# A change to a kernel

A Trainium2 kernel in raw Bass. Each change is traced through the code before it is run; then its result is given, and at the end why.

## The inputs

From the reference program:

~~~python
D_MODEL = 1024
BATCH = 1
SEQ = 1024
DEPTH = 1
N_MIXERS = 2
EPS = 1e-6
GDN_QK_HEADS = 8
GDN_V_HEADS = 16
GDN_HEAD_DIM = 128
GDN_CONV = 4
GDN_CHUNK = 64
GDN_QK_W = GDN_QK_HEADS * GDN_HEAD_DIM
GDN_V_W = GDN_V_HEADS * GDN_HEAD_DIM
GDN_CONV_W = 2 * GDN_QK_W + GDN_V_W
GDN_IN = GDN_CONV_W + GDN_V_W + 2 * GDN_V_HEADS
NSA_HEADS = 16
NSA_GROUPS = 4
NSA_HPG = NSA_HEADS // NSA_GROUPS
NSA_HEAD_DIM = 64
NSA_CMP_LEN = 32
NSA_CMP_STRIDE = 16
NSA_SLC_LEN = 64
NSA_TOP_K = 8
NSA_WINDOW = 512
NSA_QBLOCK = 128
NSA_Q_W = NSA_HEADS * NSA_HEAD_DIM
NSA_KV_W = NSA_GROUPS * NSA_HEAD_DIM
NSA_IN = 2 * NSA_Q_W + 6 * NSA_KV_W + 3 * NSA_HEADS
REL_BUCKETS = 32
REL_MAX_DIST = 128
NEG_INF = -1e30
N_HEADS_A = 4
HEAD_DIM_A = 64
W_A = N_HEADS_A * 2 * HEAD_DIM_A
N_HEADS_B = 4
HEAD_DIM_B = D_MODEL // 8
W_B = N_HEADS_B * HEAD_DIM_B
CONV_W = 4
Q_BLOCK = 128
MLSTM_CHUNK = 64
N_IN = 4 * W_A + 5 * W_B + 2 * N_HEADS_B + 2 * D_MODEL
_drawn_inputs = setup_inputs
def setup_inputs(seed=0):
    out = dict(first_inputs(seed))
    for name, value in second_inputs(seed + 1).items():
        if name != "x":
            out[name + "_2"] = value
    return out
def setup_inputs(seed=0):
    import zlib
    import numpy as np
    out = dict(_drawn_inputs(seed))
    spreads = {}
    factors = {'ada_b': 3.06}
    for name, (base, spread) in spreads.items():
        noise = np.random.default_rng([zlib.crc32(name.encode()), seed]).standard_normal(out[name].shape)
        drawn = base * np.exp(spread * noise) if base else spread * noise
        out[name] = jnp.asarray(drawn.astype(out[name].dtype))
    for name, factor in factors.items():
        out[name] = (out[name] * factor).astype(out[name].dtype)
    return out
~~~

## The kernel

This version passes the check below. Parts that the changes do not touch are left out, as marked.

~~~python
from contextlib import ExitStack
import numpy as np
import concourse.bass as bass
from concourse import mybir
F32 = mybir.dt.float32
F32R = mybir.dt.float32r
ALU = mybir.AluOpType
ACT = mybir.ActivationFunctionType
AX = mybir.AxisListType.X
P = 128
D = 1024
T = 1024
KD = D // P
NT = T // P
HALF = 512
EPS = 1e-6
QK_HEADS = 8
V_HEADS = 16
DH = 128
BLK = 32
NB = P // BLK
LANES = NT * 2 * NB
LANE_STEPS = 8
HA, DA = 4, 64
HB = 4
TAPS = 4
NEG = -1.0e30
EXP_LN = "natural_log_exp_and_others"
def bc(ap, axis, n):
    ap = ap.unsqueeze(axis)
    shape = list(ap.shape)
    shape[axis] = n
    return ap.broadcast_to(shape)
def stage_norm(nc, ctx, io, keep):
    def sb(name, shape, dt=F32):
        return own.enter_context(nc.sbuf_tensor(name, shape, dt))
    own = ExitStack()
    with own:
        sem = lambda name: ctx.enter_context(nc.semaphore(name))
        RING = 4
# ... lines 41 to 52 left out
        ps_ss = [own.enter_context(nc.psum_tensor(f"ps_ss{i}", [P, HALF], F32)) for i in range(2)]
        ps_mod = own.enter_context(nc.psum_tensor("ps_mod", [P, HALF], F32))
        ps_gate = own.enter_context(nc.psum_tensor("ps_gate", [P, HALF], F32))
# ... lines 56 to 73 left out
        with nc.Block() as block:
# ... lines 75 to 89 left out
            def _(pool):
                for k in range(0, KD, 2):
                    pool.wait_ge(hi_done, k + 1)
                    nc.gpsimd.tensor_tensor(h_lo[:, k, :], h[:, k % 3, :],
                                            h_hi[:, k, :].bitcast(F32), ALU.subtract).then_inc(lo_done[0], 1)
            @block.scalar
            def _(act):
# ... lines 97 to 106 left out
                for i in range(2):
                    nc.scalar.activation(rinv[:, i * HALF:(i + 1) * HALF], ps_ss[i][:], ACT.Ln,
                                         scale=1.0 / D, bias=keep["eps"][:, 0:1]).then_inc(ln_done, 1)
                act.wait_ge(ln_done, 2)
                nc.scalar.activation(rinv[:], rinv[:], ACT.Exp, scale=-0.5).then_inc(rinv_done, 1)
                act.wait_ge(mod_done, 3)
                for k in range(KD):
# ... lines 114 to 116 left out
                    nc.scalar.activation(h[:, k % 3, :], x_sb[:, k, :], ACT.Identity,
                                         scale=gain[:, k:k + 1], bias=mod[:, k:k + 1]).then_inc(h_done, 1)
            @block.tensor
            def _(pe):
                pe.wait_ge(const_in, 32)
                for k in range(KD):
# ... lines 123 to 126 left out
                    last.then_inc(ss_done, 1)
                for part, (bank, n) in enumerate(((ps_mod, 2 * KD), (ps_gate, KD))):
                    pe.wait_ge(acc_done, 2 * KD - 1 + part)
                    for m in range(n):
# ... lines 131 to 135 left out
            def _(dve):
                def add_up(k):
                    dve.wait_ge(ada_in[k % RING], 16 * (k // RING + 1))
                    for part, cut in enumerate((slice(0, 2 * D), slice(2 * D, 3 * D))):
                        if k == 0:
                            nc.vector.tensor_scalar(acc[:, cut], ada[:, 0, cut], cond[:, 0:1], None, ALU.mult
                                                    ).then_inc(acc_done, 1)
                        else:
                            dve.wait_ge(acc_done, 2 * (k - 1) + part + 1)
                            nc.vector.scalar_tensor_tensor(acc[:, cut], ada[:, k % RING, cut], cond[:, k:k + 1],
                                                           acc[:, cut], ALU.mult, ALU.add).then_inc(acc_done, 1)
                nc.vector.memset(keep["eps"][:], EPS).then_inc(eps_set, 1)
                dve.wait_ge(cond_done, 1)
                add_up(0)
                add_up(1)
                dve.wait_ge(rinv_done, 1)
                for k in range(KD):
                    nc.vector.tensor_tensor(x_sb[:, k, :], x_sb[:, k, :], rinv[:], ALU.mult).then_inc(xn_done, 1)
                for k in range(2, KD):
                    add_up(k)
                dve.wait_ge(mod_ready, 1)
                nc.vector.tensor_tensor(mod[:], ps_mod[:, 0:2 * KD], ada_b[:, 0:2 * KD], ALU.add).then_inc(mod_done, 1)
                dve.wait_ge(mod_done, 1)
                nc.vector.tensor_scalar_add(gain[:], mod[:, KD:2 * KD], 1.0).then_inc(mod_done, 1)
                dve.wait_ge(mod_done, 2)
                nc.vector.tensor_tensor(gain[:], gain[:], g_col[:], ALU.mult).then_inc(mod_done, 1)
                for k in range(KD):
                    dve.wait_ge(h_done, k + 1)
                    nc.vector.tensor_copy(h_hi[:, k, :], h[:, k % 3, :]).then_inc(hi_done, 1)
                    if k % 2:
                        dve.wait_ge(hi_done, k + 1)
                        nc.vector.tensor_tensor(h_lo[:, k, :], h[:, k % 3, :], h_hi[:, k, :].bitcast(F32),
                                                ALU.subtract).then_inc(lo_done[1], 1)
                dve.wait_ge(mod_ready, 2)
                nc.vector.tensor_tensor(keep["gate"][:], ps_gate[:, 0:KD], ada_b[:, 2 * KD:3 * KD], ALU.add
                                        ).then_inc(mod_done, 1)
JOBS = 6
SLOTS = NT + 2
AHEAD = 10
def plan(i):
    jobs = (list(range(4)) if i < QK_HEADS else []) + (list(range(4, JOBS)) if i else [])
    slices = [("slice", j, h, k) for j in jobs for h in range(2) for k in range(KD)]
    out, behind = [], []
    sent = 0
    def finish(s):
        j, h = s[1:3]
        out.append(("evac", j, h))
        if h == 0:
            return
        if j < 4:
            for q in range(TAPS):
                behind.append((1 + q, ("tap", j, q)))
            behind.append((15, ("silu", j)))
        if j >= 4:
            out.append(("zstore", j))
        if j == 1:
            for m, (square, total, scale) in enumerate(((1, 5, 6), (7, 11, 14), (17, 21, 22), (24, 28, 31))):
                w = (m // 2, m % 2)
                behind.append((square, ("nsquare",) + w))
                behind.append((total, ("nsum",) + w))
                behind.append((scale, ("norm",) + w))
    def send(n):
        nonlocal sent, behind
        for _ in range(min(n, len(slices) - sent)):
            s = slices[sent]
            if s[2:] == (0, 1):
                out.append(("split", s[1]))
            elif s[2:] == (0, 2):
                out.append(("weights", s[1]))
            out.append(s)
            sent += 1
            behind = [(n - 1, x) for n, x in behind]
            out.extend(x for n, x in sorted(behind, key=lambda e: e[0]) if n <= 0)
            behind = [(n, x) for n, x in behind if n > 0]
            if s[3] == KD - 1:
                finish(s)
    g = i - 1
    if i == 0:
        send(2 * 2 * KD)
        out.extend([("gcols",), ("bcast", 0), ("edge", 0)])
        for b in range(4):
            for what in ("decay", "dexp"):
                out.append((what, 0, b))
                send(4)
        send(len(slices))
        return out + [x for n, x in sorted(behind, key=lambda e: e[0])]
    if i == 1:
        out.append(("reset", 0))
        send(2)
        out.append(("queries", 0))
        for b in range(4):
            out.extend([("gram", 0, b), ("grammul", 0, b)])
            send(2)
        for b in range(4):
            out.extend([("vcols", 0, b), ("kcols", 0, b), ("vmul", 0, b), ("kmul", 0, b)])
            send(1)
    ahead = i < QK_HEADS
    out.append(("lanes_in",))
    send(AHEAD - sent)
    for q in range(LANE_STEPS):
        out.append(("lane", q))
        send(4)
# ... lines 238 to 268 left out
def stage_deltanet(nc, ctx, io, keep):
    own = ExitStack()
    with own:
        def sb(name, shape, dt=F32):
            return own.enter_context(nc.sbuf_tensor(name, shape, dt))
        def ps(name):
            return own.enter_context(nc.psum_tensor(name, [P, HALF], F32))
# ... lines 276 to 280 left out
        pre = sb("pre", [P, 2, TAPS - 1 + T])
        conv_w = sb("conv_w", [P, QK_HEADS, 4, TAPS])
        qv = sb("qv", [P, 3, T])
        kT = sb("kT", [P, 2, T])
# ... lines 285 to 290 left out
        U = sb("U", [P, NT, 2, P])
        AL = sb("AL", [P, BLK, BLK])
        UL = sb("UL", [P, BLK, BLK])
        lane_tmp = sb("lane_tmp", [P, 256])
        TD = sb("TD", [P, 2 * NT, 2 * BLK])
        PM = sb("PM", [P, 2 * NT, 2 * BLK])
        nsq = PM[:].rearrange("p u t -> p (u t)")[:, 0:HALF]
        nrm = PM[:].rearrange("p u t -> p (u t)")[:, HALF:2 * HALF]
        S = sb("S", [P, 2, P])
# ... lines 300 to 316 left out
        N_IT = QK_HEADS + 1
        N_JOBS = 1 + JOBS * QK_HEADS
# ... lines 319 to 322 left out
        pad_set = sem("b_pad"); silu_done = sem("b_silu")
        nsq_done = sem("b_nsq"); nss_done = sem("b_nss"); nln = sem("b_nln"); nexp = sem("b_nexp"); nmul = sem("b_nmul")
        z_stored = sem("b_zst")
        g_act = sem("b_gact"); g_dve = sem("b_gdve"); g_pe = sem("b_gpe"); g_out = sem("b_gout")
# ... lines 327 to 333 left out
        merge_ready = sem("b_mready"); merge_act = sem("b_mact"); merge_dve = sem("b_mdve")
# ... lines 335 to 337 left out
        N_LANE = 2 * (BLK - 1)
        N_DIAG = 16 * (2 * NB - 1)
        N_ACT, N_DVE = 5, 4
        Uu = U[:].rearrange("p c a t -> p (c a) t")
        atu = at[:].rearrange("p c a t -> p (c a) t")
        TL = AL
        def job(i, j):
            return JOBS * i - 1 + j - (4 if i == QK_HEADS else 0) if i else 1 + j
        def conv_dst(i, j):
            return (qv[:, 0, :], kT[:, i % 2, :], qv[:, 1, :], qv[:, 2, :])[j]
        def slot(i, c):
            return (NT * i + c) % SLOTS
        def gams(i, b):
            return gam[:, slot(i, 2 * b):slot(i, 2 * b) + 2]
        def before(J):
            return ((J + 1) // JOBS, (J + 1) % JOBS) if J > JOBS - 2 else (0, J - 1)
        def blk(n):
            return slice(n * BLK, (n + 1) * BLK)
        def grid(bank, lo, hi, w, n0, n1):
            return bank[lo:hi, 0:(n1 - n0) * w].rearrange("p (u t) -> p u t", t=w)
        with nc.Block() as block:
            @block.sync
            def _(sp):
                def load(J):
                    if J >= 1:
                        sp.wait_ge(w_lo_done, J)
                    sp.dma_start(w_raw[:], io["w1"][J]).then_inc(w_in, 16)
# ... lines 365 to 370 left out
                for i in range(N_IT):
                    g = i - 1
                    for s in plans[i]:
# ... lines 374 to 426 left out
                        elif s[0] == "zstore":
                            J = job(i, s[1])
# ... lines 429 to 436 left out
                for q in range(2):
                    sp.wait_ge(o_stored[q], 16 * QK_HEADS * NT // 2)
            @block.gpsimd
            def _(pool):
# ... lines 441 to 443 left out
                for i in range(N_IT):
                    g = i - 1
                    for s in plans[i]:
# ... lines 447 to 465 left out
                        elif s[0] == "queries":
                            pool.wait_ge(qexp, s[1] + 1)
                            pool.wait_ge(nmul, 4 * (s[1] + 1))
                            nc.gpsimd.tensor_tensor(qd[:], qd[:], bc(qv[:, 0, :], 1, 2), ALU.mult).then_inc(qd_done, 1)
            @block.scalar
            def _(act):
                def evac(J, h, func=ACT.Copy):
                    act.wait_ge(half_done, 2 * J + h + 1)
                    nc.scalar.activation(pre[:, J % 2, TAPS - 1 + h * HALF:TAPS - 1 + (h + 1) * HALF], p_job[h][:],
                                         func).then_inc(evac_done, 1)
# ... lines 476 to 481 left out
                act.wait_ge(evac_done, 2)
                nc.scalar.activation(gt0[0:16, :], pre[0:16, 0, TAPS - 1:], ACT.Exp, scale=-1.0).then_inc(g_act, 1)
                nc.scalar.activation(gt0[32:48, :], pre[32:48, 0, TAPS - 1:], ACT.Identity,
                                     bias=adt[32:48, 1:2]).then_inc(g_act, 1)
# ... lines 486 to 489 left out
                for i in range(N_IT):
                    g = i - 1
                    for s in plans[i]:
                        if s[0] == "evac":
                            j, h = s[1:]
                            J = job(i, j)
# ... lines 496 to 511 left out
                        elif s[0] == "tap" and s[2] == 0:
# ... lines 513 to 520 left out
                            if i >= 2 and j == 1:
                                act.wait_ge(read_ready, NT * (i - 1))
                                act.wait_ge(k_ready, 4 * (i - 1))
                            nc.scalar.activation(dst, pre[:, job(i, j) % 2, 0:T], ACT.Copy, scale=conv_w[:, i, j, 0:1]
                                                 ).then_inc(conv_step, 1)
                        elif s[0] == "silu":
# ... lines 527 to 539 left out
                        elif s[0] == "norm":
# ... lines 541 to 543 left out
                            if m >= 1:
                                act.wait_ge(nmul, m)
                            if m % 2 == 0:
                                nc.scalar.preload_act_table_set(EXP_LN)
                            nc.scalar.activation(nrm, p_pre[:], ACT.Ln, bias=keep["eps"][:, 0:1]).then_inc(nln, 1)
                            act.wait_ge(nln, m + 1)
                            nc.scalar.activation(nrm, nrm, ACT.Exp, scale=-0.5,
                                                 bias=qbias[:, w:w + 1]).then_inc(nexp, 1)
                        elif s[0] == "dexp":
# ... lines 553 to 572 left out
                        elif s[0] == "merge":
                            q = s[1]
                            act.wait_ge(merge_ready, 4 * g + q + 1)
                            if q == 0:
                                act.wait_ge(nmul, 4 * min(i + 1, QK_HEADS))
                                nc.scalar.activation(PM[32:64, :, 0:BLK], grid(p_mone, 32, 64, BLK, 0, 16),
                                                     ACT.Copy).then_inc(merge_act, 1)
                            elif q == 1:
                                nc.scalar.activation(TD[32:64, :, 0:BLK], grid(p_turn, 32, 64, BLK, 0, 16),
                                                     ACT.Copy, scale=-1.0).then_inc(merge_act, 1)
                                nc.scalar.activation(Uu[0:32, :, 32:64], grid(p_turn, 0, 32, BLK, 0, 16),
                                                     ACT.Copy, scale=-1.0).then_inc(merge_act, 1)
                            elif q == 2:
                                nc.scalar.activation(PM[64:128, 0:8, :], grid(p_mone, 64, 128, 2 * BLK, 0, 8),
                                                     ACT.Copy).then_inc(merge_act, 1)
                            else:
                                nc.scalar.activation(Uu[0:64, 0:8, 64:128], grid(p_turn, 0, 64, 2 * BLK, 0, 8),
                                                     ACT.Copy, scale=-1.0).then_inc(merge_act, 1)
                        elif s[0] == "solve":
                            m = NT * g + s[1]
# ... lines 593 to 606 left out
            def _(pe):
                def piece(J, h, k):
                    if h == 0 and k == 0:
                        pe.wait_ge(w_lo_done, J + 1)
                    if k == 0 and J >= 1:
                        pe.wait_ge(evac_done, 2 * (J - 1) + h + 1)
                    cut = slice(h * HALF, (h + 1) * HALF)
                    hi, lo = w_hi[:, J % 2, k * P:(k + 1) * P], w_lo[:, J % 2, k * P:(k + 1) * P]
                    nc.tensor.matmul(p_job[h][:], hi, h_hi[:, k, cut], start=(k == 0), stop=False)
                    nc.tensor.matmul(p_job[h][:], hi, h_lo[:, k, cut], start=False, stop=False)
                    last = nc.tensor.matmul(p_job[h][:], lo, h_hi[:, k, cut], start=False, stop=(k == KD - 1))
                    if k == KD - 1:
                        last.then_inc(half_done, 1)
# ... lines 620 to 622 left out
                for i in range(N_IT):
                    g = i - 1
                    for s in plans[i]:
# ... lines 626 to 641 left out
                        elif s[0] == "gram":
                            p, b = s[1:]
                            pe.wait_ge(nmul, 4 * (p + 1))
                            if b >= 1:
                                pe.wait_ge(gram_used, 2 * (4 * p + b))
# ... lines 647 to 668 left out
                        elif s[0] == "kcols":
                            p, b = s[1:]
                            pe.wait_ge(nmul, 4 * (p + 1))
                            if b >= 1:
                                pe.wait_ge(kd_done, 4 * p + b)
# ... lines 674 to 680 left out
                        elif s[0] == "merge":
# ... lines 682 to 684 left out
                            if q == 0:
# ... lines 686 to 688 left out
                                for u in range(2 * NT):
                                    for r, bank in enumerate((p_mone, p_mtwo)):
                                        top, low = blk(2 * r), blk(2 * r + 1)
                                        last = nc.tensor.matmul(bank[low, blk(u)], atu[top, u, low], TD[top, u, 0:BLK],
# ... lines 693 to 750 left out
            def _(dve):
                def split(J):
                    dve.wait_ge(w_in, 16 * (J + 1))
                    if J >= 2:
                        dve.wait_ge(half_done, 2 * (J - 1))
                    nc.vector.tensor_copy(w_hi[:, J % 2, :], w_raw[:]).then_inc(w_hi_done, 1)
                    dve.wait_ge(w_hi_done, J + 1)
                    nc.vector.tensor_tensor(w_lo[:, J % 2, :], w_raw[:], w_hi[:, J % 2, :].bitcast(F32),
                                            ALU.subtract).then_inc(w_lo_done, 1)
# ... lines 760 to 774 left out
                nc.vector.scalar_tensor_tensor(gt1[32:48, :], gt0[32:48, :], -1.0, gt0[32:48, :],
                                               ALU.mult, ALU.min).then_inc(g_dve, 1)
                dve.wait_ge(g_act, 5)
                nc.vector.scalar_tensor_tensor(gt0[32:48, :], gt0[32:48, :], 0.0, gt1[32:48, :],
# ... lines 779 to 787 left out
                for i in range(N_IT):
                    g = i - 1
                    for s in plans[i]:
# ... lines 791 to 802 left out
                        elif s[0] == "norm":
# ... lines 804 to 806 left out
                            dve.wait_ge(nexp, m + 1)
                            nc.vector.tensor_tensor(src, src, nrm, ALU.mult).then_inc(nmul, 1)
                        elif s[0] == "decay":
                            b = s[2]
# ... lines 811 to 845 left out
                                                    gams(p, b), ALU.mult).then_inc(gram_used, 1)
                        elif s[0] == "vmul":
                            p, b = s[1:]
                            dve.wait_ge(v_ready, 4 * p + b + 1)
                            if p >= 1:
                                dve.wait_ge(d_done, 2 * (NT * (p - 1) + 2 * b + 2))
                            else:
                                dve.wait_ge(g_out, 32)
                                dve.wait_ge(g_act, 6)
                            nc.vector.tensor_tensor(
                                vb[:, 2 * b:2 * b + 2], p_turn[:].rearrange("p (t a c) -> p t a c", t=2, a=2),
                                bc(cols[:, 2 * b:2 * b + 2, 2 * p:2 * p + 2], 3, P), ALU.mult).then_inc(vb_done, 1)
                        elif s[0] == "kmul":
                            p, b = s[1:]
                            dve.wait_ge(k_ready, 4 * p + b + 1)
                            dve.wait_ge(edge_act, p + 1)
                            if p >= 1:
                                dve.wait_ge(write_ready, NT * (p - 1) + 2 * b + 2)
                            nc.vector.tensor_tensor(
                                kd[:, 2 * b:2 * b + 2],
                                bc(p_mone[:, 0:256].rearrange("p (t c) -> p t c", t=2), 2, 2),
                                bc(edl[:, 2 * b:2 * b + 2, :], 3, P), ALU.mult).then_inc(kd_done, 1)
                        elif s[0] == "lane":
                            q = s[1]
                            if q == 0:
                                dve.wait_ge(al_in, 16 * (g + 1))
                                dve.wait_ge(eye_in, 16 * (g + 1))
                            for j in range(4 * q, min(4 * q + 4, BLK - 1)):
                                m, r, w = N_LANE * g + 2 * j, j + 1, BLK - 1 - j
                                step = lane_tmp[0:LANES, 0:r * w].rearrange("p (c i) -> p c i", i=w)
                                if m >= 1:
                                    dve.wait_ge(lane_done, m)
                                nc.vector.tensor_tensor(step, bc(UL[0:LANES, 0:r, j], 2, w),
                                                        bc(AL[0:LANES, j, r:], 1, r), ALU.mult).then_inc(lane_done, 1)
                                dve.wait_ge(lane_done, m + 1)
                                nc.vector.tensor_tensor(UL[0:LANES, 0:r, r:], UL[0:LANES, 0:r, r:], step,
                                                        ALU.subtract).then_inc(lane_done, 1)
                            if q == LANE_STEPS - 1:
                                dve.wait_ge(lane_done, N_LANE * (g + 1))
                                nc.vector.tensor_copy(TL[0:LANES], UL[0:LANES].rearrange("p c t -> p t c")
                                                      ).then_inc(turned, 1)
                        elif s[0] == "merge":
                            q = s[1]
                            dve.wait_ge(merge_ready, 4 * g + q + 1)
                            if q == 0:
                                nc.vector.tensor_copy(PM[96:128, :, 0:BLK], grid(p_mtwo, 96, 128, BLK, 0, 16)
                                                      ).then_inc(merge_dve, 1)
                            elif q == 1:
                                nc.vector.tensor_scalar(Uu[64:96, :, 96:128], grid(p_mtwo, 64, 96, BLK, 0, 16), -1.0, None,
                                                        ALU.mult).then_inc(merge_dve, 1)
                            elif q == 2:
                                nc.vector.tensor_copy(PM[64:128, 8:16, :], grid(p_mtwo, 64, 128, 2 * BLK, 8, 16)
                                                      ).then_inc(merge_dve, 1)
                            else:
                                nc.vector.tensor_scalar(Uu[0:64, 8:16, 64:128], grid(p_mone, 0, 64, 2 * BLK, 8, 16), -1.0,
                                                        None, ALU.mult).then_inc(merge_dve, 1)
                        elif s[0] == "read":
                            c = s[1]
                            m = NT * g + c
                            dve.wait_ge(read_ready, m + 1)
                            dve.wait_ge(vb_done, 4 * (g + 1))
                            dve.wait_ge(g_dve, 14)
                            if m >= 1:
                                dve.wait_ge(solve_ready, m)
                            for a in range(2):
                                hd = 2 * g + a
                                nc.vector.scalar_tensor_tensor(Dl[:, a, :], p_read[:, a * P:(a + 1) * P],
                                                               nbe[:, c, hd:hd + 1], vb[:, c, a, :],
                                                               ALU.mult, ALU.add).then_inc(d_done, 1)
                        elif s[0] == "write":
                            c = s[1]
                            m = NT * g + c
                            dve.wait_ge(write_ready, m + 1)
                            dve.wait_ge(gl_done, g + 1)
                            dve.wait_ge(s_done, 17 * g + 1 + 2 * c)
                            for a in range(2):
                                nc.vector.scalar_tensor_tensor(S[:, a, :], S[:, a, :], gl[:, c, a:a + 1],
                                                               p_write[:, a * P:(a + 1) * P],
                                                               ALU.mult, ALU.add).then_inc(s_done, 1)
def ordinals(steps):
    seen, out = {}, {}
    for s in steps:
        out[s] = seen.get(s[0], 0)
        seen[s[0]] = out[s] + 1
    return out, seen
CH_PASS = (3, 3, 2)
def stage_out(nc, ctx, io, keep):
    own = ExitStack()
    with own:
        def sb(name, shape, dt=F32):
            return own.enter_context(nc.sbuf_tensor(name, shape, dt))
# ... lines 937 to 953 left out
        p_out = [own.enter_context(nc.psum_tensor(f"p_out{i}", [P, HALF], F32)) for i in range(6)]
        p_ss = [own.enter_context(nc.psum_tensor(f"p_ss{i}", [P, HALF], F32)) for i in range(2)]
        p_s2 = p_out[4:6]
        rin2 = ob[:, 0, :]
        total = ob[:, 1:3, :]
        hn = [zb[:, q, :] for q in range(3)]
        def y(part, n):
            low, high = ((h_hi, y2_hi), (h_lo, y2_lo))[part]
            return low[:, n, :] if n < KD else high[:, n - KD, :]
# ... lines 963 to 971 left out
        with nc.Block() as block:
# ... lines 973 to 976 left out
                def load_w(m):
                    q, n = steps[m]
                    c0, cn = first_ch[q] * P, CH_PASS[q] * P
                    if m >= 2:
                        sp.wait_ge(wlo_done, m - 1)
                    sp.dma_start(w_raw[:, m % 2, 0:cn], io["w_out"][n * P:(n + 1) * P, c0:c0 + cn]
                                 ).then_inc(w_in[m % 2], 16)
# ... lines 984 to 999 left out
            def _(pool):
                def add_squares(k):
                    for r in range(2):
                        pool.wait_ge(sq2, 2 * k + r + 1)
                        if k >= 2:
                            pool.wait_ge(added, 2 * (k - 2) + r + 1)
                        if k:
                            nc.gpsimd.tensor_tensor(total[:, r, :], total[:, r, :], sq[:, r, :], ALU.add
                                                    ).then_inc(added, 1)
                for m, (q, n) in enumerate(steps):
                    cn = CH_PASS[q] * P
                    if q == 2 and 4 <= n < 4 + first_ch[2]:
# ... lines 1012 to 1026 left out
            def _(act):
                def squares(k):
                    act.wait_ge(bank_used, 2 * (k + 1))
                    for r in range(2):
                        if k >= 2:
                            act.wait_ge(added, 2 * (k - 2) + r + 1)
                        else:
                            act.wait_ge(ylo_done, V_HEADS)
                            act.wait_ge(ss_done, V_HEADS)
                        dst = sq[:, r, :] if k else total[:, r, :]
                        nc.scalar.activation(dst, x1[:, k, :], ACT.Square,
                                             scale=(fg[:, k:k + 1] if r else 1.0)).then_inc(sq2, 1)
                nc.scalar.preload_act_table_set(EXP_LN)
                for n in range(V_HEADS + 1):
# ... lines 1041 to 1045 left out
                    if n >= 1:
# ... lines 1047 to 1050 left out
                        for i in range(2):
                            nc.scalar.activation(rinv[:, i * HALF:(i + 1) * HALF], p_ss[i][:], ACT.Ln,
                                                 scale=1.0 / DH, bias=eps[:, 0:1]).then_inc(ln_done, 1)
                        act.wait_ge(ln_done, 2 * m + 2)
                        nc.scalar.activation(rinv[:], rinv[:], ACT.Exp, scale=-0.5).then_inc(rinv_done, 1)
                for k in range(KD):
                    squares(k)
                act.wait_ge(y_done, V_HEADS)
                act.wait_ge(ss2, 2)
                for i in range(2):
                    nc.scalar.activation(rinv[:, i * HALF:(i + 1) * HALF], p_ss[i][:], ACT.Ln, scale=1.0 / D,
                                         bias=eps[:, 0:1]).then_inc(ln2, 1)
                act.wait_ge(ln2, 2)
                nc.scalar.activation(rinv[:], rinv[:], ACT.Exp, scale=-0.5).then_inc(ri2, 1)
                act.wait_ge(ms2, 3)
                nc.scalar.activation(rin2, rin2, ACT.Ln, bias=eps[:, 0:1]).then_inc(ln2, 1)
                act.wait_ge(ln2, 3)
                nc.scalar.activation(rin2, rin2, ACT.Exp, scale=-0.5).then_inc(ri2, 1)
                act.wait_ge(rt_ready, 1)
                for i in range(2):
# ... lines 1071 to 1076 left out
            def _(pe):
                def sums(n):
                    pe.wait_ge(sq_done, n + 1)
                    if n >= 1:
                        pe.wait_ge(ln_done, 2 * n)
                    for i in range(2):
                        last = nc.tensor.matmul(p_ss[i][:], ones[:], sq[:, n % 2, i * HALF:(i + 1) * HALF],
                                                start=True, stop=True)
                    last.then_inc(ss_done, 1)
                sums(0)
                for m, (q, n) in enumerate(steps):
                    if q == 0 and n + 1 < V_HEADS:
                        sums(n + 1)
# ... lines 1090 to 1102 left out
                    last.then_inc(w_used, 1)
                for r, bank in enumerate((p_ss, p_s2)):
                    pe.wait_ge(added, 2 * (KD - 1) - 1 + r)
                    pe.wait_ge(ln_done, 2 * V_HEADS) if r == 0 else pe.wait_ge(bank_used, 2 * first_ch[2])
                    for i in range(2):
                        last = nc.tensor.matmul(bank[i][:], ones[:], total[:, r, i * HALF:(i + 1) * HALF],
                                                start=True, stop=True)
                    last.then_inc(ss2, 1)
# ... lines 1111 to 1117 left out
            def _(dve):
                def drain(q):
                    dve.wait_ge(w_used, V_HEADS * (q + 1))
                    dve.wait_ge(x_in, 16)
                    for c in range(CH_PASS[q]):
                        ch = first_ch[q] + c
                        for i in range(2):
                            cut = slice(i * HALF, (i + 1) * HALF)
                            nc.vector.scalar_tensor_tensor(x1[:, ch, cut], p_out[2 * c + i][:],
                                                           keep["gate"][:, ch:ch + 1], x1[:, ch, cut],
                                                           ALU.mult, ALU.add).then_inc(bank_used, 1)
                def low(k):
                    dve.wait_ge(hhi, k + 1)
                    nc.vector.tensor_tensor(h_lo[:, k, :], hn[k % 3], h_hi[:, k, :].bitcast(F32),
                                            ALU.subtract).then_inc(hlo[1], 1)
                def split_hi(m):
                    q = steps[m][0]
                    cn = CH_PASS[q] * P
                    dve.wait_ge(w_in[m % 2], 16 * (m // 2 + 1))
                    if m >= 2:
                        dve.wait_ge(w_used, m - 1)
                    nc.vector.tensor_copy(w_hi[:, m % 2, 0:cn], w_raw[:, m % 2, 0:cn]).then_inc(whi_done, 1)
                dve.wait_ge(cst, 48)
                nc.vector.tensor_tensor(fn[:], fg[:], np_col[:], ALU.mult).then_inc(fn_set, 1)
                dve.wait_ge(fn_set, 1)
                for m, (q, n) in enumerate(steps):
                    split_hi(m)
                    if q and n == 0:
# ... lines 1146 to 1178 left out
MIX_JOBS = ("qa", "ka", "va", "qb", "kb", "vb", "za", "ob", "zb")
def mix_plan(projects, recurs):
# ... lines 1181 to 1201 left out
    def weight(s):
        if s[0] == "score":
            return 2 + s[1] // 3
        return 2 * (s[0] in ("cols", "sim", "update", "turn", "apply", "out"))
    total = sum(weight(s) for s in steps)
    out, sent, passed = [], 0, 0
    def send(upto):
        nonlocal sent
        while sent < min(upto, len(slices)):
            s = slices[sent]
            if s[2:] == (0, 2):
# ... lines 1213 to 1234 left out
def stage_mix(nc, ctx, io, keep):
    own = ExitStack()
    with own:
        def sb(name, shape, dt=F32):
            return own.enter_context(nc.sbuf_tensor(name, shape, dt))
        def ps(name, n=HALF):
            return own.enter_context(nc.psum_tensor(name, [P, n], F32))
        sem = lambda name: ctx.enter_context(nc.semaphore(name))
        h_hi, h_lo, ident, ones = keep["h_hi"], keep["h_lo"], keep["ident"], keep["ones"]
        DV = DH + 1
# ... lines 1245 to 1265 left out
        PT = sb("PT", [P, NT, P])
# ... lines 1267 to 1271 left out
        C = sb("C", [P, DV])
# ... lines 1273 to 1291 left out
        N_IT = HB + 1
# ... lines 1293 to 1295 left out
        N_JOBS = 1 + nj * HB
        NTURN = sum((i + 4) // 4 for i in range(NT))
# ... lines 1298 to 1313 left out
        def job(i, j):
            return nj * i - 2 + j - (6 if i == HB else 0) if i else 1 + j
        with nc.Block() as block:
            @block.sync
            def _(sp):
                def load(J):
                    if J >= 1:
                        sp.wait_ge(w_lo_done, J)
                    sp.dma_start(w_raw[:], io["w2"][J]).then_inc(w_in, 16)
# ... lines 1323 to 1365 left out
                def split_lo(J):
                    pool.wait_ge(w_hi_done, J + 1)
                    nc.gpsimd.tensor_tensor(w_lo[:, J % 2, :], w_raw[:], w_hi[:, J % 2, :].bitcast(F32),
                                            ALU.subtract).then_inc(w_lo_done, 1)
# ... lines 1370 to 1381 left out
            def _(act):
                def evac(J, h, out, func=ACT.Copy, scale=1.0):
                    act.wait_ge(half_done, 2 * J + h + 1)
                    nc.scalar.activation(out[:, h * HALF:(h + 1) * HALF], p_job[h][:], func,
                                         scale=scale).then_inc(evac_done, 1)
                nc.scalar.preload_act_table_set(EXP_LN)
                evac(0, 0, pre[:, TAPS - 1:])
# ... lines 1389 to 1395 left out
                for i in range(N_IT):
                    g = i - 1
                    o, n = order[i]
                    for s in plans[i]:
                        if s[0] == "evac":
                            j, h = s[1:]
                            J = job(i, j)
# ... lines 1403 to 1427 left out
                        elif s[0] == "gcols":
# ... lines 1429 to 1431 left out
                            nc.scalar.activation(cols[:, 1], p_t[:, 32:64].rearrange("p (t h) -> p t h", h=HB),
                                                 ACT.Exp, scale=-1.0).then_inc(g_act, 1)
                        elif s[0] == "silu":
                            act.wait_ge(conv_step, 8 * (i + 1))
# ... lines 1436 to 1461 left out
                        elif s[0] == "blend":
# ... lines 1463 to 1466 left out
                            nc.scalar.activation(sc[:, t % 2, 1, 0:w], sc[:, t % 2, 1, 0:w], ACT.Copy,
                                                 scale=r1[:, t % 2:t % 2 + 1]).then_inc(p1_done, 1)
                        elif s[0] == "cols":
                            w, h = s[1:]
# ... lines 1471 to 1498 left out
                        elif s[0] == "update":
# ... lines 1500 to 1502 left out
                            if m >= 1:
                                act.wait_ge(out_ready, m)
                            nc.scalar.activation(hb[:], p_u[:, 0:P], ACT.Copy, scale=den[:, 1:2]).then_inc(hb_done, 1)
                        elif s[0] == "out":
                            c = s[1]
# ... lines 1508 to 1517 left out
                def piece(J, h, k):
                    if h == 0 and k == 0:
                        pe.wait_ge(w_lo_done, J + 1)
                    if k == 0 and J >= 1:
                        pe.wait_ge(evac_done, 2 * (J - 1) + h + 1)
                    cut = slice(h * HALF, (h + 1) * HALF)
                    hi, lo = w_hi[:, J % 2, k * P:(k + 1) * P], w_lo[:, J % 2, k * P:(k + 1) * P]
                    nc.tensor.matmul(p_job[h][:], hi, h_hi[:, k, cut], start=(k == 0), stop=False)
                    nc.tensor.matmul(p_job[h][:], hi, h_lo[:, k, cut], start=False, stop=False)
                    last = nc.tensor.matmul(p_job[h][:], lo, h_hi[:, k, cut], start=False, stop=(k == KD - 1))
                    if k == KD - 1:
                        last.then_inc(half_done, 1)
# ... lines 1530 to 1626 left out
                def split_hi(J):
                    dve.wait_ge(w_in, 16 * (J + 1))
                    if J >= 2:
                        dve.wait_ge(half_done, 2 * (J - 1))
                    nc.vector.tensor_copy(w_hi[:, J % 2, :], w_raw[:]).then_inc(w_hi_done, 1)
# ... lines 1632 to 1779 left out
MERGE_JOBS = ([("ga", c) for c in range(KD)] + [("gb", 0)]
              + [job for c in range(1, KD) for job in (("gb", c), ("ab", c - 1))] + [("ab", KD - 1)])
def stage_merge(nc, ctx, io, keep):
    own = ExitStack()
    with own:
        def sb(name, shape, dt=F32):
            return own.enter_context(nc.sbuf_tensor(name, shape, dt))
        def ps(name):
            return own.enter_context(nc.psum_tensor(name, [P, HALF], F32))
        sem = lambda name: ctx.enter_context(nc.semaphore(name))
        h_hi, h_lo, ident, ones, eps = (keep[n] for n in ("h_hi", "h_lo", "ident", "ones", "eps"))
        NY = HA + HB
# ... lines 1792 to 1816 left out
        NJ = len(MERGE_JOBS)
        at = {job: J for J, job in enumerate(MERGE_JOBS)}
        LAST_GATE = at[("gb", KD - 1)]
# ... lines 1820 to 1824 left out
        with nc.Block() as block:
            @block.sync
            def _(sp):
                def load(J):
                    if J >= 2:
                        sp.wait_ge(w_lo_done, J - 1)
                    sp.dma_start(w_raw[:, J % 2, :], io["w3"][J]).then_inc(w_in[J % 2], 16)
# ... lines 1832 to 1876 left out
                def split_lo(J):
                    pool.wait_ge(w_hi_done, J + 1)
                    nc.gpsimd.tensor_tensor(w_lo[:, J % 2, :], w_raw[:, J % 2, :], w_hi[:, J % 2, :].bitcast(F32),
                                            ALU.subtract).then_inc(w_lo_done, 1)
# ... lines 1881 to 1898 left out
            def _(act):
                def square(n):
                    if n < HA:
                        act.wait_ge(in_a[n % 2], 16 * (n // 2 + 1))
                    else:
                        act.wait_ge(ob_done, n - HA + 1)
                    if n >= 1:
                        act.wait_ge(ss_done, n)
                    nc.scalar.activation(sq[:], ab[:, n % 2, :], ACT.Square).then_inc(sq_done, 1)
                def gate(J, dst):
                    G = J if J < KD else KD + MERGE_JOBS[J][1]
                    act.wait_ge(job_done, J + 1)
                    for i in range(2):
                        nc.scalar.activation(dst[:, i * HALF:(i + 1) * HALF], banks[2 * (G % 2) + i][:],
                                             ACT.Sigmoid).then_inc(sg_done, 1)
                def merged_hi(k):
                    act.wait_ge(m3, k + 1)
                    nc.scalar.activation(h_hi[:, k, :], mg[:, k, :], ACT.Copy).then_inc(mg_hi, 1)
                def wo_part(k):
                    act.wait_ge(wo_in[k], 16)
                    nc.scalar.activation(y_hi[:, k, :], wo_raw[k], ACT.Copy).then_inc(wo_hi, 1)
                square(0)
                for n in range(NY):
# ... lines 1922 to 1928 left out
                    act.wait_ge(ln_done, 2 * n + 2)
                    nc.scalar.activation(rinv[:], rinv[:], ACT.Exp, scale=-0.5).then_inc(ri_done, 1)
                    if n + 1 < NY:
                        square(n + 1)
# ... lines 1933 to 1949 left out
                for t in range(NT):
# ... lines 1951 to 1959 left out
                    act.wait_ge(r_done, t + 1)
                    nc.scalar.activation(rr[:, 0:1], rr[:, 0:1], ACT.Ln, scale=1.0 / D, bias=eps[:, 0:1]).then_inc(r_ln, 1)
                    act.wait_ge(r_ln, 2 * t + 1)
                    nc.scalar.activation(rr[:, 0:1], rr[:, 0:1], ACT.Exp, scale=-0.5).then_inc(r_ln, 1)
            @block.tensor
            def _(pe):
                def sums(n):
                    pe.wait_ge(sq_done, n + 1)
                    if n >= 1:
                        pe.wait_ge(ln_done, 2 * n)
                    for i in range(2):
                        last = nc.tensor.matmul(p_ss[i][:], ones[:], sq[:, i * HALF:(i + 1) * HALF],
                                                start=True, stop=True)
                    last.then_inc(ss_done, 1)
                def three(bank, J, k, hi_rhs, lo_rhs, first, final):
                    hi, lo = w_hi[:, J % 2, k * P:(k + 1) * P], w_lo[:, J % 2, k * P:(k + 1) * P]
                    nc.tensor.matmul(bank, hi, hi_rhs, start=first, stop=False)
                    nc.tensor.matmul(bank, hi, lo_rhs, start=False, stop=False)
                    return nc.tensor.matmul(bank, lo, hi_rhs, start=False, stop=final)
                for J, (what, c) in enumerate(MERGE_JOBS):
# ... lines 1980 to 1993 left out
                    else:
                        G = c + KD * (what == "gb")
# ... lines 1996 to 2005 left out
                def residual(t):
                    pe.wait_ge(x_in[t % 2], 16 * (t // 2 + 1))
                    if t >= 2:
                        pe.wait_ge(fx, t - 1)
                    else:
                        pe.wait_ge(m2, KD)
                    for k in range(KD):
                        last = nc.tensor.transpose(banks[4 + 2 * (t % 2) + k // 4][:, (k % 4) * P:(k % 4 + 1) * P],
                                                   xt[t % 2][:, k, :], ident[:])
                    last.then_inc(x_ready, 1)
# ... lines 2016 to 2039 left out
                def split_hi(J):
                    dve.wait_ge(w_in[J % 2], 16 * (J // 2 + 1))
                    if J >= 2:
                        dve.wait_ge(job_done, J - 1)
                    nc.vector.tensor_copy(w_hi[:, J % 2, :], w_raw[:, J % 2, :]).then_inc(w_hi_done, 1)
                def open_out(n):
                    if HA <= n < NY:
                        dve.wait_ge(in_a[n % 2], 16 * (n // 2 + 1))
                        nc.vector.tensor_tensor(ab[:, n % 2, :], ab[:, n % 2, :], y_hi[:, n, :].bitcast(F32), ALU.mult
                                                ).then_inc(ob_done, 1)
# ... lines 2050 to 2136 left out
def _col(v):
    return np.ascontiguousarray(v.reshape(-1, P).transpose())
def _constants():
    s, t = np.meshgrid(np.arange(P), np.arange(P), indexing="ij")
    q, c = np.meshgrid(np.arange(P), np.arange(T), indexing="ij")
    dist = q - (c - (T - P))
    alibi = np.stack([np.where(dist >= 0, 2.0 ** (-8.0 * (h + 1) / HA) * dist, -NEG) for h in range(HA)], axis=1)
    return {
        "ident": np.eye(P, dtype=np.float32),
        "ones": np.ones((P, P), np.float32),
        "tri": np.where(t >= s, 0.0, NEG).astype(np.float32),
        "eye": np.tile(np.eye(BLK, dtype=np.float32), (LANES, 1, 1)),
        "alibi": alibi.astype(np.float32),
    }
# ... lines 2151 to 2204 left out
def build(nc, io):
    with ExitStack() as ctx:
        def sb(name, shape, dt=F32):
            return ctx.enter_context(nc.sbuf_tensor(name, shape, dt))
        keep = {
# ... lines 2210 to 2212 left out
            "const_in": ctx.enter_context(nc.semaphore("const_in")),
            "eps_set": ctx.enter_context(nc.semaphore("eps_set")),
# ... lines 2215 to 2222 left out
SCRATCH = {
# ... lines 2224 to 2234 left out
def kernel(**inputs):
# ... lines 2236 to 2240 left out
    for name, a in arrays.items():
        io[name] = nc.dram_tensor("in_" + name, a.shape, F32, kind="ExternalInput").ap()
    for name, shape in SCRATCH.items():
        io[name] = nc.dram_tensor(name, shape, F32, kind="Internal").ap()
    io["out"] = nc.dram_tensor("out_x", (T, D), F32, kind="ExternalOutput").ap()
# ... lines 2246 to 2249 left out
~~~

## The check

Each version is built for the chip and then run in the instruction-level simulator with its race detector on. The run must end, and the outputs must be finite and agree with the reference within bounds. A version can fail by a data race, a semaphore race, a deadlock, NaN or inf, wrong values, a read of memory that it has not written, or a refusal by the build. The simulator fills memory that was never written with NaN and refuses most reads of bytes that still belong to an earlier tile.

## Change 1, to the kernel above

~~~diff
--- before.py
+++ after.py
@@ -189,7 +189,7 @@
         if j >= 4:
             out.append(("zstore", j))
         if j == 1:
-            for m, (square, total, scale) in enumerate(((1, 5, 6), (7, 11, 14), (17, 21, 22), (24, 28, 31))):
+            for m, (square, total, scale) in enumerate(((1, 5, 6), (7, 11, 14), (20, 30, 31), (32, 36, 38))):
                 w = (m // 2, m % 2)
                 behind.append((square, ("nsquare",) + w))
                 behind.append((total, ("nsum",) + w))
~~~

### Trace

1. One hunk in `plan`, in the tuple opened by `if j == 1`. For m=2 the delays go from (17,21,22) to (20,30,31). For m=3 they go from (24,28,31) to (32,36,38). This moves `nsquare`, `nsum` and `norm` of w=(1,0) and (1,1) in the plan that every engine walks. Touched: `nsq` and `nrm` (both inside `PM`), `p_pre`, `kT[:, i % 2]`, and `nsq_done`, `nss_done`, `nln`, `nexp`, `nmul`. No shape or index changes.

2. Positions. A job is 16 slices, so job 1 half 1 finishes at sent=32, and an entry with delay n comes out at 32+n. m=0: 33, 37, 38. m=1: 39, 43, 46. m=2 was 49, 53, 54 and is now 52, 62, 63. m=3 was 56, 60, 63 and is now 64, 68, 70.

3. Do the norm steps still come in order? nsquare: 33, 39, 52, 64. nsum: 37, 43, 62, 68. norm: 38, 46, 63, 70. Square m=3 at 64 still follows norm m=2 at 63. The counts `nln, m + 1`, `nexp, m + 1` and `nmul, m` depend only on this order, so they hold.

4. Is k complete before its square? `silu` of job 1 is at 32+15=47 and square m=2 is at 52. That distance grows.

5. Does another activation now fall between norms? `silu` of job 2 is at 48+15=63. Norm m=3 was at 63 too but entered `behind` earlier, so it came first. Now norm m=2 at 63 precedes that silu and norm m=3 at 70 follows it. `if m % 2 == 0` preloads `EXP_LN` for m=2 only. The Trainium skill says a back-end pass puts a load before each activation that needs one, and a miss would give a wrong result without a fault. With that pass the cost is a table switch, not wrong values.

6. Trip i=0. Jobs 0..3 give 64 slices. `send(2 * 2 * KD)` sends 32 and eight sends of 4 reach 64. nsquare m=3 comes out at 64. Left in `behind`: nsum with 4, norm with 6, job 3's taps with 1..4, silu with 15. `return out + [...]` adds them sorted: taps 0 to 2, nsum, tap 3, norm, silu. All precede plan 1, whose `gram` waits for `nmul` 4 and whose `queries` does too. This trip closes.

7. Trips i=1..7. There are 96 slices. At i=1: send(2), four send(2), four send(1) give 14; `send(AHEAD - sent)` adds nothing; lanes add 32, giving 46. At i=2..7: 10+32=42. Neither version has placed norm m=3 by the end of the lanes. Trip i=8 holds only jobs 4 and 5, so it has no norm.

8. Who needs the last norm? ACT at merge q=0: `act.wait_ge(nmul, 4 * min(i + 1, QK_HEADS))`. For i=1 that is 8, reached only by the DVE multiply of norm m=3 in the same plan, which waits for `nexp` from ACT's own norm step. If merge 0 stands before norm m=3 in the list, ACT waits on work further down its own queue. At i=2 the wait is 12 with the same shape. So merge 0 must follow slice 63 in the old plan and slice 70 in the new one.

9. Where does merge 0 stand? The sends after the lanes are in left-out lines of `plan`. The old plan needed at least 63-42=21 further slices before merge 0 at i≥2; the new one needs 28. With merge 0 at 63 to 69 the wait closes a cycle; at 70 or later it does not. Only 26 slices would then be left for four merges and eight chunks of read, solve and write.

10. Same question on PE: `gram` and `kcols` wait for `nmul` 4*(p+1). PE must have issued nsum m=3, now at 68, before them. For p=i in the tail of plan i, this is the same kind of bound, and its position is also left out.

11. Could `PM` be overwritten instead? The nmul wait at q=0 guards ACT's first write to `PM`. DVE runs norm m=3 in its own order, and `merge_ready` guards its merge copies. If the order in the list is kept, `PM` stays safe; if it is broken, ACT stops first. A race is therefore not the leading suspicion.

12. Weighing: semaphore counts, k's readiness and i=0 close. The riskiest place is merge 0's wait for `nmul` against a norm delayed by seven slices. Filler slices are scarce in the merge and chunk phase, so merge 0 likely stands soon after the old position 63. The forecast leans to ACT waiting for a multiply behind its own queue at i=1 or i=2, with a pass nearly as likely if the hidden sends reach 70.

Verdict before the run: it deadlocks (chance of passing: 45 in 100).

### Result

The version failed with a data race.

~~~text
RaceCondition: Single-core race (core 0)
WRITE(PM) without proper synchronization with prior op READ(PM) which is DVE instruction #203, but this WRITE is only synchronized with DVE instructions through #201.
Prior Instruction I-8088 : DVE TensorTensor wait:S[b_nexp]>=8 out=[dt.float32@kT_set+1536:[[2048, 128], [1, 512]]] in=[dt.float32@kT_set+1536:[[2048, 128], [1, 512]], dt.float32@PM_set+512:[[1024, 128], [1, 512]]] op=AluOpType.mult  update:S[b_nmul]++1
Current Instruction I-8093 : DVE TensorCopy wait:S[b_mready]>=1 out=[dt.float32@PM_set+98304:[[1024, 32], [64, 16], [1, 32]]] in=[dt.float32@p_mtwo_set+49152:[[512, 32], [1, 512]]]  update:S[b_mdve]++1
~~~

## Trying a fix

The prior DVE instruction #203 waits for `b_nexp` 8. Since its wait is `nexp, m + 1`, it is the norm multiply with m=7: plan i=1, w=(1,1). It reads `nrm`, the columns of `PM` from 512 on. The current DVE copy waits only for `b_mready` 1, so it is merge q=0 with g=0. It writes `PM[96:128, :, 0:BLK]`, which overlaps those columns. Queue order does not cover the read, and behind its `merge_ready` wait the write is synchronized with DVE only through #201. The `(32, 36, 38)` entry puts that norm at slice 70, close before the merge; the synchronisation that covered it before likely rested on left-out steps. DVE has to wait for the multiply's own `nmul`, as ACT does at its q=0. Waiting there keeps all the delays. The later DVE write of `PM`, at q=2, follows that wait.

~~~diff
--- before.py
+++ after.py
@@ -889,4 +889,5 @@
                             dve.wait_ge(merge_ready, 4 * g + q + 1)
                             if q == 0:
+                                dve.wait_ge(nmul, 4 * min(i + 1, QK_HEADS))
                                 nc.vector.tensor_copy(PM[96:128, :, 0:BLK], grid(p_mtwo, 96, 128, BLK, 0, 16)
                                                       ).then_inc(merge_dve, 1)
~~~

The new wait needs `nmul` 8 at i=1, and #203 supplies it earlier in the same queue, so the read of `PM` is over before the copy. At i=8 the count stays at 32. The remaining risk is order at i=2 and later: the lanes end at slice 42 instead of 46, so merge 0 may stand before norm m=3 at 70. ACT would then stop, and DVE too. That position rests on left-out sends, so a pass is only moderately likely. Chance of passing: 66 in 100.

The patched version passed the check.

The run confirms that the added `nmul` wait closes the reported race and that no cycle over merge 0 hides behind it; the patched version was not run on a chip. The patch cures the fault and gives up no part of the change. Where the earlier cover came from is partly printed: `plan` prints the step `split`, and its wait `dve.wait_ge(w_hi_done, J + 1)` is printed too, but DVE's branch for that step is left out.

## Why change 1 failed

The deciding rule comes from the message: in the check, program order on DVE does not count as ordering. A later write needs an explicit drain, or a wait, made directly or carried through another engine, that covers the earlier read. The wait may count the read's own increment or that of a later compute instruction in DVE's queue.

In the kernel before the change the m=3 norm stood at slice 63. `split` for job 4 is emitted at slice 65, and its `dve.wait_ge(w_hi_done, J + 1)` waits for a copy issued after the multiply. That likely supplied the ordering by accident. With the norm moved, the multiply comes after that wait, and the next split is at 81.

On a chip the effect is unclear and not run. The Trainium skill measures stale same-engine reads after writes. It does not measure a write after a read, and describes a drain that an instruction not held may precede.

The trace in hindsight. Step 11 went wrong. It said of the race that "DVE runs norm m=3 in its own order" and that "`merge_ready` guards its merge copies", and expected ACT's `nmul` wait to stop first if the order broke. The message shows that behind the `merge_ready` wait the copy is synchronized with DVE only through #201, short of the multiply. The `nmul` wait stands on ACT and covers ACT's write to `PM[32:64, ...]`, not DVE's. The kernel itself waits on DVE's own semaphores elsewhere, as in `dve.wait_ge(lane_done, m + 1)`, which shows that queue order was not relied upon. Carrying step 2's slice 70 against the split at 65 would have shown the lost cover.

Steps 8 and 9 state correctly when a cycle would close at merge 0; step 12 and the verdict wrongly leaned to that cycle. The message already shows the multiply ahead of the merge copy at i=1. The patched version keeps ACT's wait and both new rows of delays, and it runs to the end, so no later plan closes the cycle either. Step 10's concern for `gram` and `kcols` is likewise not borne out.

To carry over. When a plan moves a read of a reused buffer later, check each later write of that buffer, on the same engine too, for a wait that covers the read in its new place. A wait on another engine's branch supplies it only if a wait of the writing engine carries it over before the write. A wait that now comes before the read does not supply it.
